# A change to a kernel

A Trainium2 kernel in raw Bass. Each change is traced through the code before it is run; then its result is given, and at the end why.

## The inputs

From the reference program:

~~~python
D_MODEL = 1024
BATCH = 1
SEQ = 256
DEPTH = 2
HEAD_DIM = 64
SWA_Q_HEADS = 8
SWA_KV_HEADS = 2
SWA_G = SWA_Q_HEADS // SWA_KV_HEADS
DSA_Q_HEADS = 8
DSA_KV_HEADS = 1
DSA_G = DSA_Q_HEADS // DSA_KV_HEADS
IDX_HEADS = 8
IDX_DIM = 32
TOPK_MAX = 256
WINDOW = 128
BLOCK = 128
ROPE_THETA = 10000.0
PLE_DIM = 256
MIX_WIDTH = (SWA_Q_HEADS + DSA_Q_HEADS) * HEAD_DIM
D_FF = -(-(8 * D_MODEL) // (3 * 256)) * 256
DN_ALPHA = (2 * DEPTH) ** 0.25
DN_BETA = (8 * DEPTH) ** -0.25
LN_EPS = 1e-5
NEG = -1e30
IN_SIZES = (SWA_Q_HEADS * HEAD_DIM, SWA_KV_HEADS * HEAD_DIM, SWA_KV_HEADS * HEAD_DIM,
            DSA_Q_HEADS * HEAD_DIM, DSA_KV_HEADS * HEAD_DIM, DSA_KV_HEADS * HEAD_DIM,
            IDX_HEADS * IDX_DIM, IDX_DIM, IDX_HEADS)
IN_COLS = sum(IN_SIZES)
MEM_LEN = 256
MLA_HEADS = 8
MLA_NOPE = 64
MLA_ROPE = 32
MLA_V = 64
MLA_Q_RANK = 384
MLA_KV_RANK = 256
ROPE_BASE = 10000.0
NSA_HEADS = 8
NSA_KV_HEADS = 2
NSA_GROUP = NSA_HEADS // NSA_KV_HEADS
NSA_DH = 64
def setup_inputs(seed=0):
    out = dict(first_inputs(seed))
    for name, value in second_inputs(seed + 1).items():
        if name != "x":
            out[name + "_2"] = value
    return out
def setup_inputs(seed=0):
    import zlib
    import numpy as np
    out = dict(_drawn_inputs(seed))
    spreads = {}
    factors = {'attn_sinks': 8.0,
     'idx_k_g': 7.342,
     'idx_k_b': 8.0,
     'ln_in_g_2': 2.711,
     'ln_mem_g_2': 8.0,
     'ln_mem_b_2': 5.586,
     'mla_cq_g_2': 8.0,
     'mla_ckv_g_2': 8.0,
     'nsa_pe_k_2': 8.0,
     'nsa_w1_k_2': 3.11,
     'nsa_b1_k_2': 8.0,
     'nsa_w2_k_2': 3.294,
     'nsa_pe_v_2': 8.0,
     'nsa_b1_v_2': 8.0,
     'ffn_conv_b_2': 6.466}
    for name, (base, spread) in spreads.items():
        noise = np.random.default_rng([zlib.crc32(name.encode()), seed]).standard_normal(out[name].shape)
        drawn = base * np.exp(spread * noise) if base else spread * noise
        out[name] = __import__('jax').numpy.asarray(drawn.astype(out[name].dtype))
    for name, factor in factors.items():
        out[name] = (out[name] * factor).astype(out[name].dtype)
    return out
~~~

## The kernel

This version passes the check below. Parts that the changes do not touch are left out, as marked.

~~~python
from contextlib import ExitStack
import math
import numpy as np
import concourse.bass as bass
from concourse import mybir
F32 = mybir.dt.float32
F32R = mybir.dt.float32r
I32 = mybir.dt.int32
ALU = mybir.AluOpType
ACT = mybir.ActivationFunctionType
AX = mybir.AxisListType
P = 128
S = 256
NT = S // P
D = 1024
KD = D // P
L = 2
TC = 256
FF = 2816
FS = FF // TC
H = 8
DH = 64
# ... lines 23 to 31 left out
IN1_ORDER = (6, 5, 3, 4, 0, 1, 2)
CQ, CKV, KR, NQ, KC, KSL, VSL, KWN, VWN, GL, IN2 = 0, 384, 640, 672, 1184, 1440, 1568, 1696, 1824, 1952, 1976
QR, KVR = 384, 256
# ... lines 35 to 40 stand in the diff
def constants():
# ... lines 42 to 57 left out
    out = {
        "ident": np.eye(P), "causal": causal, "band": band, "alibi": alibi.reshape(P, H * S),
        "cmpbias": cmp.reshape(P, NT * H * (NC + 1)), "valid": valid,
# ... lines 61 to 66 stand in the diff
        return a.rearrange("(k p) n -> p k n", p=P)
    def ffn(block, l, gate, up, down):
# ... lines 69 to 74 left out
        for s in range(1, FS):
# ... lines 76 to 85 stand in the diff
            tiles.append(((1, "pg", l, k), rows(w["w_pg"][l])[:, :, k * TC:(k + 1) * TC]))
        gu = rows(w["w_gu"][l])
        ffn(1, l, gu[:, :, 0:FF], gu[:, :, FF:2 * FF], rows(w["w_down"][l]))
    for l in range(L):
        for k in range(8):
            tiles.append(((2, "in", l, k), rows(w["w_in_2"][l])[:, :, k * TC:min((k + 1) * TC, IN2)]))
        for k in range(2):
            tiles.append(((2, "uq", l, k), rows(w["mla_w_uq_2"][l])[:, :, k * 384:(k + 1) * 384]))
# ... lines 94 to 101 stand in the diff
        ffn(2, l, up[:, :, FF:2 * FF], up[:, :, 0:FF], rows(w["ffn_w_down_2"][l]))
    return tiles, {key: c for c, (key, _) in enumerate(tiles)}
# ... lines 104 to 116 left out
def build(nc, w, c, out):
# ... lines 118 to 123 stand in the diff
        def sb(name, shape, dt=F32):
            return ctx.enter_context(nc.sbuf_tensor(name, [P] + shape, dt))
        def sem(name):
            return ctx.enter_context(nc.semaphore(name))
        with nc.sbuf_tensor("raw", [P, NL, 2048], F32) as raw:
            pass
        wlo = sb("wlo", [NL, 2048], F32R)
        whi = sb("whi", [NW, 2048], F32R)
        xtok = sb("xtok", [NT, D])
        sy = sb("sy", [2, 2048])
        xhi = sb("xhi", [KD, S], F32R)
        xlo = sb("xlo", [KD, S], F32R)
        gb = sb("gb", [2, D])
        r1 = sb("r1", [4096])
        r2 = sb("r2", [4608])
# ... lines 139 to 144 stand in the diff
        band = sb("band", [S])
# ... lines 146 to 167 left out
        memhi = sb("memhi", [KD, S], F32R)
        memlo = sb("memlo", [KD, S], F32R)
# ... lines 170 to 187 left out
        psw = ctx.enter_context(nc.psum_tensor("psw", [P, 4, 512], F32))
        psa = ctx.enter_context(nc.psum_tensor("psa", [P, 4, 512], F32))
# ... lines 190 to 192 left out
        tile_done = sem("tile_done")
# ... lines 194 to 199 left out
        gb_loaded = sem("gb_loaded")
# ... lines 201 to 210 left out
        x_ready = sem("x_ready")
        act_turned = sem("act_turned")
        act_hi = sem("act_hi")
        act_ready = sem("act_ready")
# ... lines 215 to 236 left out
        o_ready = sem("o_ready")
# ... lines 238 to 243 left out
        mem_loaded = sem("mem_loaded")
# ... lines 245 to 268 left out
        cmp_turned = sem("cmp_turned")
# ... lines 270 to 276 stand in the diff
        xexp_done = sem("xexp_done")
# ... lines 278 to 282 left out
        prow = r3[:, 0:5 * P].rearrange("p (j c) -> p j c", j=5)
# ... lines 284 to 290 stand in the diff
        proj1 = r1[:, 0:NT * IN1].rearrange("p (t c) -> p t c", t=NT)
        roped = r2[:, 0:NT * 13 * P].rearrange("p (t c) -> p t c", t=NT)
        omix = r2[:, 0:NT * D].rearrange("p (t c) -> p t c", t=NT)
        headT = r3[:, 0:13 * S].rearrange("p (b s) -> p b s", b=13)
# ... lines 295 to 301 stand in the diff
        proj2 = r1[:, 0:NT * IN2].rearrange("p (t c) -> p t c", t=NT)
        qm = r2[:, 0:NT * H * MD].rearrange("p (t c) -> p t c", t=NT)
# ... lines 304 to 320 left out
        xkT = r1[:, 0:2048].rearrange("p (k s) -> p k s", k=KD)
        xvt = r1[:, 2048:4096].rearrange("p (t d) -> p t d", t=NT)
# ... lines 323 to 329 left out
        def tile_view(buf, n, i):
            ap = tiles[i][1]
            kt, cols = ap.shape[1], ap.shape[2]
            return buf[:, i % n, 0:kt * cols].rearrange("p (k c) -> p k c", k=kt)
# ... lines 334 to 336 left out
        def bank2(ps, b):
# ... lines 338 to 345 stand in the diff
            return ap.unsqueeze(2).broadcast_to([P, ap.shape[1], n])
        norms = {}
# ... lines 348 to 374 stand in the diff
        last_tiles = []
        for l in range(L):
# ... lines 377 to 385 stand in the diff
        const_dmas = [(causal[:], c["causal"]), (band[:], c["band"])]
        for l in range(L):
# ... lines 388 to 414 left out
        block = ctx.enter_context(nc.Block())
        @block.sync
        def _(sp):
            for t in range(NT):
                sp.dma_start(xtok[:, t, :], w["x"][0, t * P:(t + 1) * P, :]).then_inc(x_loaded, 16)
# ... lines 420 to 450 stand in the diff
                    for dst, src in angle_dmas:
                        sp.dma_start(dst, src).then_inc(angles_loaded, 16)
                if i >= 2:
                    for dst, src, loaded in small[0:8]:
# ... lines 455 to 460 stand in the diff
                i = ti[key]
                if i in pool_tiles:
                    pe.wait_ge(lo_pool, sum(1 for x in pool_tiles if x <= i))
                else:
                    pe.wait_ge(lo_ready, i + 1 - sum(1 for x in pool_tiles if x <= i))
                return tile_view(whi, NW, ti[key]), tile_view(wlo, NL, ti[key])
            def product(o, lh, ll, rh, rl, first, last):
                pe.matmul(o, lh, rh, start=first, stop=False)
                pe.matmul(o, lh, rl, start=False, stop=False)
                return pe.matmul(o, ll, rh, start=False, stop=last)
            def by_tokens(key, outs, ah, al, ready=None):
                wh, wl = take(key)
                kt = wh.shape[1]
                for t in range(NT):
                    for k in range(kt):
                        if ready is not None and t == 0 and k % 2 == 0:
                            pe.wait_ge(act_ready, 4 * turn[ready] + k // 2 + 1)
                        tok = slice(t * P, (t + 1) * P)
                        ins = product(outs[t], ah[:, k, tok], al[:, k, tok], wh[:, k, :], wl[:, k, :],
                                      k == 0, k == kt - 1)
                    if key in part and t == 0:
                        ins.then_inc(part_done, 1)
                ins.then_inc(tile_done, 1)
            def by_features(key, bank, ah, al, ready=None):
                wh, wl = take(key)
                kt = wh.shape[1]
                for ch in range(TC // P):
                    for k in range(kt):
                        if ready is not None and ch == 0 and k % 2 == 0:
                            pe.wait_ge(act_ready, 4 * turn[ready] + k // 2 + 1)
                        cols = slice(ch * P, (ch + 1) * P)
                        ins = product(bank[:, ch, :], wh[:, k, cols], wl[:, k, cols], ah[:, k, :], al[:, k, :],
                                      k == 0, k == kt - 1)
                ins.then_inc(tile_done, 1)
# ... lines 495 to 502 left out
            def norm_turns(key, ps, src=xtok):
                pe.wait_ge(x_ready, NT * (norms[key]["n"] + 1))
                turns(src, ps)
            def p_turns(l, bank):
                pe.wait_ge(p_loaded, 16 * (l + 1))
                for kk in range(2):
                    for t in range(NT):
# ... lines 510 to 515 stand in the diff
                for i in range(first, first + count + 2):
                    if i < first + count:
                        u, hf = divmod(i, 2)
                        kind, t = units[u][2:]
# ... lines 520 to 523 left out
                        for b in range(2):
                            for a in range(2):
                                h = a * 4 + hf * 2 + b
# ... lines 527 to 544 stand in the diff
                    if first <= i - 1 < first + count:
                        n = i - 1
                        u, hf = divmod(n, 2)
                        kind, t = units[u][2:]
# ... lines 549 to 587 left out
            for l in range(L):
                pe.wait_ge(p_ready, l + 1)
                wh, wl = take((1, "pp", l, 0))
                for k4 in range(4):
# ... lines 592 to 597 left out
                    ins.then_inc(pp_part if k4 < 3 else tile_done, 1)
                x_in = (1, "in", 0) if l == 0 else (1, "2", l - 1)
                norm_turns(x_in, psa)
                for q, k in enumerate(IN1_ORDER):
# ... lines 602 to 605 left out
                    cols = min(TC, IN1 - k * TC)
# ... lines 607 to 613 stand in the diff
# ... lines 614 to 658 left out
                for k in range(4):
                    bank = bank2(psw, k)
# ... lines 661 to 668 left out
            for l in range(L):
                x_in = (2, "in", 0) if l == 0 else (2, "3", l - 1)
                for k in range(8):
                    if k >= 4:
                        pe.wait_ge(proj2_ready, 8 * l + k - 3)
                    cols = min(TC, IN2 - k * TC)
# ... lines 675 to 685 stand in the diff
# ... lines 686 to 789 left out
                pe.wait_ge(o_ready, unit0(2, l) + 6)
                turns(omix, psw)
# ... lines 792 to 814 stand in the diff
                            ins = pe.matmul(psw[:, 2 * t + h // 2, (h % 2) * S:(h % 2 + 1) * S],
                                            xqT[:, 2 * h + kk, t * P:(t + 1) * P], xkT[:, 2 * h + kk, :],
# ... lines 817 to 842 left out
        def _(act):
            nxt = [0]
            def split(i):
# ... lines 846 to 848 left out
                nc.scalar.activation(tile_flat(whi, NW, i), tile_flat(raw, NL, i), ACT.Copy).then_inc(hi_ready, 1)
            def serve(key):
                while nxt[0] <= min(ti[key] + NW, n_tiles - 1):
                    split(nxt[0])
                    nxt[0] += 1
            def turned_hi(key, ps, hi=xhi):
                for b in range(4):
                    act.wait_ge(act_turned, 4 * turn[key] + b + 1)
                    nc.scalar.activation(hi[:, 2 * b:2 * b + 2, :], bank2(ps, b), ACT.Copy).then_inc(act_hi, 1)
# ... lines 858 to 863 stand in the diff
                for i in range(first, first + count + 1):
                    if i < first + count:
                        u, hf = divmod(i, 2)
                        kind, t = units[u][2:]
# ... lines 868 to 873 left out
                        for b in range(2):
                            for a in range(2):
                                h = a * 4 + hf * 2 + b
                                ins = nc.scalar.activation(soft[:, u % 2, h, 0:nk], soft[:, u % 2, h, 0:nk], ACT.Exp,
# ... lines 878 to 883 stand in the diff
                            act.wait_ge(pt_done, m + 1)
                            if m >= 4:
# ... lines 886 to 891 stand in the diff
            split(2)
            nxt[0] = 3
            for l in range(L):
                for k4 in range(4):
                    if k4 < 3:
                        act.wait_ge(pp_part, 3 * l + k4 + 1)
                    else:
                        act.wait_ge(tile_done, ti[(1, "pp", l, 0)] + 1)
                    nc.scalar.activation(ple[:, :, k4 * TC:(k4 + 1) * TC], bank2(psw, k4),
                                         ACT.Copy).then_inc(pp_ready, 1)
# ... lines 902 to 906 left out
                for q, k in enumerate(IN1_ORDER):
                    cols = min(TC, IN1 - k * TC)
                    act.wait_ge(tile_done, ti[(1, "in", l, k)] + 1)
# ... lines 910 to 915 stand in the diff
                        nc.scalar.activation(pcol[:, j, 0:n], psa[:, 2 + j // 4, (j % 4) * P:(j % 4) * P + n], ACT.Copy)
# ... lines 917 to 941 left out
                for s in range(FS + 1):
                    f = FS * l + s
                    if s < FS:
# ... lines 945 to 947 left out
                        act.wait_ge(tile_done, ti[(1, "g", l, s)] + 1)
# ... lines 949 to 951 left out
                    if s == FS and l + 1 < L:
                        p_high(l + 1, 2 * ((l + 1) * FS % 2))
                    if s >= 1:
                        serve((1, "d", l, s - 1))
            for l in range(L):
                turned_hi((2, "in", 0) if l == 0 else (2, "3", l - 1), psw)
                for k in range(8):
                    cols = min(TC, IN2 - k * TC)
                    act.wait_ge(tile_done, ti[(2, "in", l, k)] + 1)
# ... lines 961 to 968 stand in the diff
# ... lines 969 to 975 left out
                for j in range(2):
                    act.wait_ge(tile_done, ti[(2, "uq", l, j)] + 1)
# ... lines 978 to 1005 left out
                for b in range(4):
                    act.wait_ge(mla_turned, 8 * l + b + 5)
                    nc.scalar.activation(mkT[0:MD, 2 * b:2 * b + 2, :], bank2(psa, b)[0:MD], ACT.Copy).then_inc(mla_ready, 1)
# ... lines 1009 to 1012 left out
                nc.scalar.activation(pcT, psa[:, 0, :].rearrange("p (j q) -> p j q", j=4), ACT.Copy).then_inc(cmp_pT, 1)
                attention(2, l)
# ... lines 1015 to 1033 stand in the diff
                    serve((2, "xq", l, k))
# ... lines 1035 to 1073 left out
        def _(dve):
# ... lines 1075 to 1080 left out
            def serve(key):
                while nxt[0] <= min(ti[key] + NW, n_tiles - 1):
                    if nxt[0] not in pool_tiles:
                        split(nxt[0])
                    nxt[0] += 1
            def norm(key, x, chunks, before=lambda t: None):
                nm = norms[key]
                for t in range(NT):
                    before(t)
                    dve.drain()
                    v.bn_aggr(meanvar[:, t, :], stats[:, t, 0:chunks, :])
                    dve.drain()
                    v.tensor_scalar(vare[:, t:t + 1], meanvar[:, t, 1:2], LN_EPS, None, ALU.add).then_inc(ln_var, 1)
                    if t == 0:
                        dve.wait_ge(gb_loaded, 32 * (nm["n"] + 1))
                    v.scalar_tensor_tensor(out=x[:, t, :], in0=x[:, t, :], scalar=meanvar[:, t, 0:1],
                                           in1=nm["place"][:, 0, :], op0=ALU.subtract, op1=ALU.mult)
                    dve.wait_ge(ln_rstd, NT * nm["n"] + t + 1)
                    dve.drain()
                    v.scalar_tensor_tensor(out=x[:, t, :], in0=x[:, t, :], scalar=rstd[:, t:t + 1],
                                           in1=nm["place"][:, 1, :], op0=ALU.mult, op1=ALU.add).then_inc(x_ready, 1)
            def half_stats(x, t):
                for half in range(2):
                    v.bn_stats(stats[:, t, half, :], x[:, t, half * 512:(half + 1) * 512])
            def turned_lo(key, ps, hi=xhi, lo=xlo):
                for b in range(4):
                    dve.wait_ge(act_hi, 4 * turn[key] + b + 1)
                    ks = slice(2 * b, 2 * b + 2)
                    v.tensor_tensor(lo[:, ks, :], bank2(ps, b), hi[:, ks, :].bitcast(F32),
                                    ALU.subtract).then_inc(act_ready, 1)
# ... lines 1111 to 1155 left out
            def residual_norm(keys, norm_key):
                def piece(k, ts, ps):
# ... lines 1158 to 1163 left out
                for k in range(3):
                    dve.wait_ge(tile_done, ti[keys[k]] + 1)
# ... lines 1166 to 1172 stand in the diff
                    piece(3, slice(t, t + 1), residual_banks(keys[3])[t].unsqueeze(1))
                norm(norm_key, xtok, 4, last)
            def ffn_norm(block, l, norm_key, join):
                key = (block, "d", l, FS - 1)
                def last(t):
                    if t == 0:
                        dve.wait_ge(part_done, part[key])
# ... lines 1180 to 1234 left out
            for l in range(L):
# ... lines 1236 to 1241 left out
                for q, k in enumerate(IN1_ORDER):
# ... lines 1243 to 1267 left out
                    if q == 2:
                        for t in range(NT):
# ... lines 1270 to 1272 left out
                            rope(x, cos32[:, t, :], sin32[:, t, :], a, b, [
                                (roped[:, t, 10 * P:12 * P].rearrange("p (h d) -> p h d", h=8), lambda z: z[:, 0:8, :]),
# ... lines 1275 to 1280 stand in the diff
                            x = proj1[:, t, QB:QB + 576].rearrange("p (h d) -> p h d", h=9)
                            a = t1[:, 0:576].rearrange("p (h d) -> p h d", h=9)
                            b = t2[:, 0:576].rearrange("p (h d) -> p h d", h=9)
                            rope(x, cos64[:, t, :], sin64[:, t, :], a, b, [
                                (roped[:, t, 5 * P:9 * P].rearrange("p (r a d) -> p a r d", a=2, d=DH),
                                 lambda z: z[:, 0:8, :].rearrange("p (a r) d -> p a r d", a=2)),
                                (roped[:, t, 9 * P:10 * P].rearrange("p (h d) -> p h d", h=2),
                                 lambda z: z[:, 8:9, :].broadcast_to([P, 2, DH]))]).then_inc(qkb_roped, 1)
# ... lines 1289 to 1318 left out
                def finish(u, kind, t):
# ... lines 1320 to 1322 left out
                    v.reciprocal(rden[:, u % 2, :], den[:, u % 2, :])
# ... lines 1324 to 1330 stand in the diff
                turned_lo((1, "mix", l), psw)
# ... lines 1332 to 1375 left out
            for l in range(L):
                turned_lo((2, "in", 0) if l == 0 else (2, "3", l - 1), psw)
                for k in range(8):
                    serve((2, "in", l, k))
                    if k == 2:
# ... lines 1381 to 1401 left out
# ... lines 1402 to 1412 stand in the diff
                    v.tensor_copy(cT_hi[:, ks, :], ctmp[:, ks, :])
# ... lines 1414 to 1497 left out
                def finish2(u, kind, t):
# ... lines 1499 to 1505 stand in the diff
                        return
# ... lines 1507 to 1510 left out
                    v.tensor_tensor(omix[:, t, 512:1024], omix[:, t, 512:1024], otmp[:], ALU.add).then_inc(o_ready, 1)
# ... lines 1512 to 1523 stand in the diff
                    dve.wait_ge(xs_done, NT * l + t + 1)
# ... lines 1525 to 1574 left out
        def _(pool):
            g = nc.gpsimd
            def norm_scale(key):
                for t in range(NT):
# ... lines 1579 to 1586 stand in the diff
                                        tile_flat(whi, NW, i).bitcast(F32), ALU.subtract).then_inc(lo_pool, 1)
# ... lines 1588 to 1590 left out
            pool.wait_ge(tables_ready, 1)
# ... lines 1592 to 1597 stand in the diff
                t2 = pt[:, 2:4, :].rearrange("p a b -> p (a b)")[:, 384:1024].rearrange("p (h d) -> p h d", h=10)
                for t in range(NT):
# ... lines 1600 to 1607 left out
# ... lines 1608 to 1613 stand in the diff
                if l == L - 1:
                    norm_scale((2, "in", 0))
                low_parts(ti[(1, "d", l, FS - 1)])
# ... lines 1617 to 1624 stand in the diff
# ... lines 1625 to 1627 left out
                for e in range(2):
# ... lines 1629 to 1635 stand in the diff
                low_parts(ti[(2, "d", l, FS - 1)])
# ... lines 1637 to 1660 left out
~~~

## The check

Each version is built for the chip and then run in the instruction-level simulator with its race detector on. The run must end, and the outputs must be finite and agree with the reference within bounds. A version can fail by a data race, a semaphore race, a deadlock, NaN or inf, wrong values, a read of memory that it has not written, or a refusal by the build. The simulator fills memory that was never written with NaN and refuses most reads of bytes that still belong to an earlier tile.

## Change 1, to the kernel above

~~~diff
--- before.py
+++ after.py
@@ -35,6 +35,8 @@
 NC = 15
 MD = 96
 KVW = 160
+SLOTS1 = (0, 1, 2, 3, 4, 5, 6, 7)
+SLOTS2 = (0, 1, 2, 4, 6, 7, 8, 10)
 NL = 5
 NW = 3
 SWA, DSA, SLC, WIN, MLA = "swa", "dsa", "slc", "win", "mla"
@@ -61,6 +63,8 @@
         "inv": np.broadcast_to(inv, (P, 32)), "mcos": np.cos(ang), "msin": np.sin(ang),
     }
     return {k: np.ascontiguousarray(v, dtype=np.float32) for k, v in out.items()}
+def during_attention(block, l):
+    return [(block - 1, 4 * l + k) for k in range(4)]
 def plan_tiles(w):
     tiles = []
     def rows(a):
@@ -76,10 +80,14 @@
             gu(s)
             d(s - 1)
         d(FS - 1)
+    def memory_tiles(block, l):
+        for lm, k in during_attention(block, l):
+            tiles.append(((2, "kv", lm, k), rows(w["xa_wkv_2"][lm])[:, :, k * TC:(k + 1) * TC]))
     for l in range(L):
         tiles.append(((1, "pp", l, 0), rows(w["w_pp"][l])))
         for k in IN1_ORDER:
             tiles.append(((1, "in", l, k), rows(w["w_in"][l])[:, :, k * TC:min((k + 1) * TC, IN1)]))
+        memory_tiles(1, l)
         for k in range(4):
             tiles.append(((1, "o", l, k), rows(w["w_o"][l])[:, :, k * TC:(k + 1) * TC]))
         for k in range(4):
@@ -94,8 +102,8 @@
         tiles.append(((2, "ukv", l, 0), rows(w["mla_w_ukv_2"][l])))
         tiles.append(((2, "w1", l, 0), rows(w["nsa_w1_k_2"][l])))
         tiles.append(((2, "w1", l, 1), rows(w["nsa_w1_v_2"][l])))
-        for name, key, n in (("out", "w_out_2", 4), ("kv", "xa_wkv_2", 8), ("xq", "xa_wq_2", 4),
-                             ("xo", "xa_wo_2", 4)):
+        memory_tiles(2, l)
+        for name, key, n in (("out", "w_out_2", 4), ("xq", "xa_wq_2", 4), ("xo", "xa_wo_2", 4)):
             for k in range(n):
                 tiles.append(((2, name, l, k), rows(w[key][l])[:, :, k * TC:(k + 1) * TC]))
         up = rows(w["ffn_w_up_2"][l])
@@ -118,6 +126,11 @@
     tiles, ti = plan_tiles(w)
     units, chunk0 = plan_units()
     n_tiles = len(tiles)
+    slots = {1: SLOTS1, 2: SLOTS2}
+    def memory_slot(block, l, step):
+        if step not in slots[block]:
+            return None
+        return 16 * (block - 1) + 8 * l + slots[block].index(step)
     def unit0(block, l):
         return next(u for u, x in enumerate(units) if x[0] == block and x[1] == l)
     with ExitStack() as ctx:
@@ -139,6 +152,7 @@
         r3 = sb("r3", [4096])
         rt = sb("rt", [2048])
         pt = sb("pt", [4, 512])
+        plo = sb("plo", [512], F32R)
         rr = sb("rr", [2560], F32R)
         ident = sb("ident", [P])
         causal = sb("causal", [S])
@@ -270,7 +284,10 @@
         cmp_pT = sem("cmp_pT")
         cmp_pv = sem("cmp_pv")
         cmp_o = sem("cmp_o")
-        kv_ready = sem("kv_ready")
+        kv_part = sem("kv_part")
+        kv_staged = sem("kv_staged")
+        kv_stored = sem("kv_stored")
+        kv_loaded = sem("kv_loaded")
         xq_ready = sem("xq_ready")
         xs_done = sem("xs_done")
         xmax_done = sem("xmax_done")
@@ -284,7 +301,7 @@
         angs = r3[:, 1024:1024 + 6 * NT * 32].rearrange("p (j c) -> p j c", j=6)
         iscore = r3[:, 13 * S:13 * S + NT * S].rearrange("p (t k) -> p t k", t=NT)
         dmask = r2[:, NT * 13 * P:NT * 13 * P + NT * S].rearrange("p (t k) -> p t k", t=NT)
-        memory = r2[:, 0:NT * D].rearrange("p (t d) -> p t d", t=NT)
+        memory = sy[:, 1, :].rearrange("p (t d) -> p t d", t=NT)
         gb2 = r3[:, 0:2 * D].rearrange("p (i d) -> p i d", i=2)
         gbm = r3[:, 2 * D:4 * D].rearrange("p (i d) -> p i d", i=2)
         soft = sy[:].rearrange("p b (h k) -> p b h k", h=H)
@@ -295,7 +312,9 @@
         relu = sy[:, 1, :].rearrange("p (h k) -> p h k", h=H)
         ple = rt[:].rearrange("p (t d) -> p t d", t=NT)
         ptok = pt[:, 0, :].rearrange("p (t d) -> p t d", t=NT)
-        pT_hi, pT_lo = memhi[:, 0:2, :], memlo[:, 0:2, :]
+        pT_hi = rr[:, 2048:2560].rearrange("p (k s) -> p k s", k=2)
+        pT_lo = plo[:].rearrange("p (k s) -> p k s", k=2)
+        stage = [r1[:, 3584:4096].rearrange("p (b c) -> p b c", b=2), gb[:, 1, 512:1024].rearrange("p (b c) -> p b c", b=2)]
         hidh = rr[:, 0:1024].rearrange("p (b c s) -> p b c s", b=2, c=2)
         hidl = rr[:, 1024:2048].rearrange("p (b c s) -> p b c s", b=2, c=2)
         alibi = rt[:].rearrange("p (h k) -> p h k", h=H)
@@ -338,8 +357,7 @@
             return ps[:, b, :].rearrange("p (t c) -> p t c", t=2)
         def residual_banks(key):
             k = key[3]
-            split_tile = k == 3 and key in part
-            return [bank2(psw, k)[:, 0, :], bank2(psa, 0)[:, 1, :] if split_tile else bank2(psw, k)[:, 1, :]]
+            return [bank2(psw, k)[:, 0, :], bank2(psa, 0)[:, 1, :] if k == 3 else bank2(psw, k)[:, 1, :]]
         def bc(ap, n):
             return ap.unsqueeze(1).broadcast_to([P, n, ap.shape[1]])
         def bci(ap, n):
@@ -348,27 +366,27 @@
         def add_norm(key, g, b, place=gb):
             norms[key] = dict(n=len(norms), g=g, b=b, place=place)
         add_norm((1, "in", 0), w["ln_in_g"], w["ln_in_b"])
+        add_norm((2, "mem", 0), w["ln_mem_g_2"], w["ln_mem_b_2"], gbm)
         for l in range(L):
             add_norm((1, "1", l), w["ln1_g"][l], w["ln1_b"][l])
             add_norm((1, "2", l), w["ln2_g"][l], w["ln2_b"][l])
         add_norm((2, "in", 0), w["ln_in_g_2"], w["ln_in_b_2"], gb2)
-        add_norm((2, "mem", 0), w["ln_mem_g_2"], w["ln_mem_b_2"], gbm)
         for l in range(L):
             add_norm((2, "1", l), w["ln1_g_2"][l], w["ln1_b_2"][l])
             add_norm((2, "2", l), w["ln2_g_2"][l], w["ln2_b_2"][l])
             add_norm((2, "3", l), w["ln3_g_2"][l], w["ln3_b_2"][l])
-        gb_before = {0: [(1, "in", 0)]}
+        gb_before = {0: (1, "in", 0), 3: (2, "mem", 0)}
         for l in range(L):
-            gb_before[ti[(1, "in", l, IN1_ORDER[6])]] = [(1, "1", l)]
-            gb_before[ti[(1, "g", l, 2)]] = [(1, "2", l)]
-            gb_before[ti[(2, "kv", l, 1)]] = [(2, "1", l)]
-            gb_before[ti[(2, "xo", l, 0)]] = [(2, "2", l)]
-            gb_before[ti[(2, "g", l, 3)]] = [(2, "3", l)]
-        gb_before[ti[(1, "g", 1, 4)]] = [(2, "in", 0), (2, "mem", 0)]
-        turn_keys = [(1, "in", 0)]
+            gb_before[ti[(1, "in", l, IN1_ORDER[6])]] = (1, "1", l)
+            gb_before[ti[(1, "g", l, 2)]] = (1, "2", l)
+            gb_before[ti[(2, "xq", l, 1)]] = (2, "1", l)
+            gb_before[ti[(2, "xo", l, 0)]] = (2, "2", l)
+            gb_before[ti[(2, "g", l, 3)]] = (2, "3", l)
+        gb_before[ti[(1, "g", 1, 4)]] = (2, "in", 0)
+        turn_keys = [(1, "in", 0), (2, "mem", 0)]
         for l in range(L):
             turn_keys += [(1, "mix", l), (1, "1", l)] + ([(1, "2", l)] if l + 1 < L else [])
-        turn_keys += [(2, "in", 0), (2, "mem", 0)]
+        turn_keys += [(2, "in", 0)]
         for l in range(L):
             turn_keys += [(2, "mix", l), (2, "1", l), (2, "xa", l), (2, "2", l)] + ([(2, "3", l)] if l + 1 < L else [])
         turn = {key: e for e, key in enumerate(turn_keys)}
@@ -377,9 +395,11 @@
             last_tiles += [(1, "o", l, 3), (1, "d", l, FS - 1)]
         for l in range(L):
             last_tiles += [(2, "out", l, 3), (2, "xo", l, 3), (2, "d", l, FS - 1)]
-        part = {key: q + 1 for q, key in enumerate(x for x in last_tiles if x[1] != "out")}
-        pool_tiles = [1, 2] + [ti[key] + q for key in last_tiles if key[1] != "out" for q in (2, 3)]
-        pool_tiles = [i for i in pool_tiles if i < n_tiles]
+        part = {key: q + 1 for q, key in enumerate(last_tiles)}
+        pool_tiles = [1, 2] + [ti[key] + q for key in last_tiles for q in (2, 3)]
+        pool_tiles += [ti[(2, "kv", l, k)] + NW for l in range(L) for k in range(8)]
+        pool_tiles = sorted(i for i in pool_tiles if i < n_tiles)
+        kv_halves = nc.dram_tensor("kv_halves", (L * 8 * 2, P, TC), F32, kind="Internal").ap()
         angle_dmas = [(inv[:], c["inv"])]
         angle_dmas += [(pos_i[:, t:t + 1], w["positions"][0, t * P:(t + 1) * P].rearrange("(p o) -> p o", o=1))
                        for t in range(NT)]
@@ -420,31 +440,39 @@
             sp.dma_start(ident[:], c["ident"]).then_inc(ident_loaded, 16)
             def load_gb(key):
                 x = norms[key]
-                if x["place"] is not gb:
+                if x["place"] is gb2:
                     sp.wait_ge(x_ready, NT * (norms[(1, "1", 1)]["n"] + 1))
-                elif x["n"]:
+                elif x["place"] is gb and x["n"]:
                     sp.wait_ge(x_ready, NT * x["n"])
                 sp.dma_start(x["place"][:, 0, :], x["g"].partition_broadcast(P)).then_inc(gb_loaded, 16)
                 sp.dma_start(x["place"][:, 1, :], x["b"].partition_broadcast(P)).then_inc(gb_loaded, 16)
             small = [(dst, src, consts_loaded) for dst, src in const_dmas]
             small += [(dst, src, params_loaded) for dst, src in param_dmas]
             for i in range(n_tiles):
-                for norm_key in gb_before.get(i, []):
-                    if tiles[i][0][1] == "kv":
-                        sp.wait_ge(o_ready, unit0(2, tiles[i][0][2]) + 6)
-                    load_gb(norm_key)
+                key = tiles[i][0]
+                if key[1] == "xq" and key[3] == 1:
+                    l = key[2]
+                    sp.wait_ge(o_ready, unit0(2, l) + 6)
+                    sp.wait_ge(kv_stored, 16 * 8 * (L + l + 1))
+                    load_gb(gb_before[i])
+                    mine = kv_halves[16 * l:16 * (l + 1)]
+                    sp.dma_start(xkT, mine[0:8].rearrange("n p s -> p n s")).then_inc(kv_loaded, 16)
+                    for t in range(NT):
+                        sp.dma_start(xvt[:, t, :].rearrange("p (k c) -> p k c", k=4),
+                                     mine[8 + t:16:2].rearrange("k p c -> p k c")).then_inc(kv_loaded, 16)
+                elif i in gb_before:
+                    load_gb(gb_before[i])
                 if i >= NL:
                     sp.wait_ge(tile_done, i - NL + 1)
-                key = tiles[i][0]
                 if key == (1, "d", 1, FS - 1):
                     sp.wait_ge(hid_ready, FS + 5)
                     sp.dma_start(rt[:], c["alibi"]).then_inc(alibi_loaded, 16)
-                if key == (1, "g", 1, 5):
+                if i == 2:
                     for t in range(NT):
                         sp.dma_start(memory[:, t, :], w["mem_2"][0, t * P:(t + 1) * P, :]).then_inc(mem_loaded, 16)
                 if key[1] == "pp":
                     if key[2] >= 1:
-                        sp.wait_ge(x_ready, NT * 2 * key[2])
+                        sp.wait_ge(x_ready, NT * (norms[(1, "1", key[2] - 1)]["n"] + 1))
                     sp.dma_start(ptok, w["p"][key[2], 0].rearrange("(t p) d -> p t d", p=P)).then_inc(p_loaded, 16)
                 sp.dma_start(tile_view(raw, NL, i), tiles[i][1]).then_inc(tile_loaded[i % NL], 16)
                 if i == 0:
@@ -455,6 +483,7 @@
                         sp.dma_start(dst, src).then_inc(loaded, 16)
                     small = small[8:]
             sp.wait_ge(stored, 16 * NT)
+            sp.wait_ge(kv_stored, 16 * 16 * L)
         @block.tensor
         def _(pe):
             def take(key):
@@ -510,6 +539,23 @@
                         ins = pe.transpose(psw[:, bank, kk * S + t * P:kk * S + (t + 1) * P],
                                            ptok[:, t, kk * P:(kk + 1) * P], ident[:])
                 ins.then_inc(p_turned, 1)
+            def memory_half(n):
+                key, half = (2, "kv", n // 16, n // 2 % 8), n % 2
+                if half == 0:
+                    wh, wl = take(key)
+                else:
+                    wh, wl = tile_view(whi, NW, ti[key]), tile_view(wlo, NL, ti[key])
+                if n:
+                    pe.wait_ge(kv_staged, n)
+                piece = slice(half * P, (half + 1) * P)
+                for k in range(KD):
+                    if key[3] < 4:
+                        ins = product(psa[:, 3, 0:TC], wh[:, k, piece], wl[:, k, piece], memhi[:, k, :],
+                                      memlo[:, k, :], k == 0, k == KD - 1)
+                    else:
+                        ins = product(psa[:, 3, 0:TC], memhi[:, k, piece], memlo[:, k, piece], wh[:, k, :],
+                                      wl[:, k, :], k == 0, k == KD - 1)
+                ins.then_inc(tile_done if half else kv_part, 1)
             def attention(block, l, qT, kT, v, ready=lambda kind, t: None):
                 first = 2 * unit0(block, l)
                 count = 2 * sum(1 for x in units if x[0] == block and x[1] == l)
@@ -527,18 +573,21 @@
                                 ins = pe.matmul(psw[:, 2 * (i % 2) + a, b * S:b * S + nk],
                                                 qT(kind, h, t), kT(kind, h, nk), start=True, stop=True)
                         ins.then_inc(scores_done, 1)
+                    n = memory_slot(block, l, i - first)
+                    if n is not None:
+                        memory_half(n)
                     if i - 2 >= first:
                         n = i - 2
                         u, hf = divmod(n, 2)
                         kind, t = units[u][2:]
                         pe.wait_ge(pt_ready, chunk0[n + 1])
-                        if hf == 0 and u >= 2:
-                            pe.wait_ge(o_ready, u - 1)
+                        if hf == 0 and u >= 1:
+                            pe.wait_ge(o_ready, u)
                         blk = [(b, a, kb) for b in range(2) for a in range(2) for kb in range(t + 1)]
                         for q, (b, a, kb) in enumerate(blk):
                             h = a * 4 + hf * 2 + b
                             m = chunk0[n] + q // 4
-                            ins = pe.matmul(psa[:, 2 + u % 2, h * DH:(h + 1) * DH],
+                            ins = pe.matmul(psa[:, 2, h * DH:(h + 1) * DH],
                                             pt[:, m % 4, (q % 4) * P:(q % 4 + 1) * P], v(kind, h, kb),
                                             start=(kb == 0), stop=(kb == t))
                         ins.then_inc(pv_done, 1)
@@ -607,7 +656,10 @@
                     bank = bank2(psw, q % 4)
                     by_tokens((1, "in", l, k), [bank[:, t, 0:cols] for t in range(NT)], xhi, xlo,
                               x_in if q == 0 else None)
+                    if l == 0 and q == 5:
+                        norm_turns((2, "mem", 0), psa, memory)
                 if l == 0:
+                    pe.wait_ge(act_ready, 4 * (turn[(2, "mem", 0)] + 1))
                     pe.wait_ge(params_loaded, 16 * n_param_dmas)
                     for j, n in enumerate(param_rows):
                         ins = pe.transpose(psa[:, 2 + j // 4, (j % 4) * P:(j % 4) * P + n], prow[0:n, j, :],
@@ -675,11 +727,7 @@
                     bank = bank2(psw, k % 4)
                     by_tokens((2, "in", l, k), [bank[:, t, 0:cols] for t in range(NT)], xhi, xlo,
                               x_in if k == 0 else None)
-                    if l == 0 and k == 5:
-                        norm_turns((2, "mem", 0), psa, memory)
                 pe.wait_ge(c_normed, l + 1)
-                if l == 0:
-                    pe.wait_ge(act_ready, 4 * (turn[(2, "mem", 0)] + 1))
                 for b in range(3):
                     for kk in range(2 if b < 2 else 1):
                         for t in range(NT):
@@ -792,23 +840,11 @@
                 for k in range(4):
                     by_tokens((2, "out", l, k), residual_banks((2, "out", l, k)), xhi, xlo,
                               (2, "mix", l) if k == 0 else None)
-                def memory_product(k):
-                    if k >= 4:
-                        pe.wait_ge(kv_ready, 8 * l + k - 3)
-                    bank = bank2(psa, k % 4)
-                    if k < 4:
-                        by_features((2, "kv", l, k), bank, memhi, memlo)
-                    else:
-                        by_tokens((2, "kv", l, k), [bank[:, t, :] for t in range(NT)], memhi, memlo)
-                for k in range(2):
-                    memory_product(k)
-                norm_turns((2, "1", l), psw)
-                for k in range(2, 8):
-                    memory_product(k)
+                norm_turns((2, "1", l), psa)
                 for k in range(4):
                     by_features((2, "xq", l, k), bank2(psw, k), xhi, xlo, (2, "1", l) if k == 0 else None)
                 pe.wait_ge(xq_ready, 4 * (l + 1))
-                pe.wait_ge(kv_ready, 8 * (l + 1))
+                pe.wait_ge(kv_loaded, 48 * (l + 1))
                 for t in range(NT):
                     for h in range(4):
                         for kk in range(2):
@@ -858,6 +894,16 @@
             def p_high(l, bank):
                 act.wait_ge(p_turned, l + 1)
                 nc.scalar.activation(pT_hi, bank2(psw, bank), ACT.Copy).then_inc(p_hi, 1)
+            def memory_store(n, place):
+                if n % 2:
+                    act.wait_ge(tile_done, ti[(2, "kv", n // 16, n // 2 % 8)] + 1)
+                else:
+                    act.wait_ge(kv_part, n // 2 + 1)
+                if n >= 2:
+                    act.wait_ge(kv_stored, 16 * (n - 1))
+                nc.scalar.activation(place, psa[:, 3, 0:TC], ACT.Copy).then_inc(kv_staged, 1)
+                act.wait_ge(kv_staged, n + 1)
+                act.dma_start(kv_halves[n], place).then_inc(kv_stored, 16)
             def attention(block, l):
                 first = 2 * unit0(block, l)
                 count = 2 * sum(1 for x in units if x[0] == block and x[1] == l)
@@ -878,6 +924,9 @@
                                                            bias=nmx[:, u % 2, h:h + 1], scale=1.0,
                                                            accum_out=den[:, u % 2, h:h + 1])
                         ins.then_inc(exp_done, 1)
+                    half = memory_slot(block, l, i - first)
+                    if half is not None:
+                        memory_store(half, stage[block - 1][:, half % 2, :])
                     if i - 1 >= first:
                         n = i - 1
                         for m in range(chunk0[n], chunk0[n + 1]):
@@ -886,6 +935,8 @@
                                 owner = max(x for x in range(len(chunk0) - 1) if chunk0[x] <= m - 4)
                                 act.wait_ge(pv_done, owner + 1)
                             nc.scalar.activation(pt[:, m % 4, :], psa[:, m % 2, :], ACT.Copy).then_inc(pt_ready, 1)
+                    if half is not None and half % 2:
+                        serve((2, "kv", half // 16, half // 2 % 8))
             split(0)
             p_high(0, 0)
             split(1)
@@ -910,6 +961,8 @@
                     nc.scalar.activation(proj1[:, :, k * TC:k * TC + cols], bank2(psw, q % 4)[:, :, 0:cols],
                                          ACT.Copy).then_inc(proj_ready, 1)
                     serve((1, "in", l, k))
+                    if l == 0 and q == 5:
+                        turned_hi((2, "mem", 0), psa, memhi)
                 if l == 0:
                     act.wait_ge(params_turned, 1)
                     for j, n in enumerate(param_rows):
@@ -961,8 +1014,6 @@
                     nc.scalar.activation(proj2[:, :, k * TC:k * TC + cols], bank2(psw, k % 4)[:, :, 0:cols],
                                          ACT.Copy).then_inc(proj2_ready, 1)
                     serve((2, "in", l, k))
-                    if l == 0 and k == 5:
-                        turned_hi((2, "mem", 0), psa, memhi)
                 for b in range(3):
                     act.wait_ge(c_turned, 3 * l + b + 1)
                     for kk in range(2 if b < 2 else 1):
@@ -1015,19 +1066,7 @@
                 turned_hi((2, "mix", l), psw)
                 for k in range(4):
                     serve((2, "out", l, k))
-                def memory_evac(k):
-                    act.wait_ge(tile_done, ti[(2, "kv", l, k)] + 1)
-                    if k < 4:
-                        nc.scalar.activation(xkT[:, 2 * k:2 * k + 2, :], bank2(psa, k % 4), ACT.Copy).then_inc(kv_ready, 1)
-                    else:
-                        nc.scalar.activation(xvt[:, :, (k - 4) * TC:(k - 3) * TC], bank2(psa, k % 4),
-                                             ACT.Copy).then_inc(kv_ready, 1)
-                    serve((2, "kv", l, k))
-                for k in range(2):
-                    memory_evac(k)
-                turned_hi((2, "1", l), psw)
-                for k in range(2, 8):
-                    memory_evac(k)
+                turned_hi((2, "1", l), psa)
                 for k in range(4):
                     act.wait_ge(tile_done, ti[(2, "xq", l, k)] + 1)
                     nc.scalar.activation(xqT[:, 2 * k:2 * k + 2, :], bank2(psw, k), ACT.Copy).then_inc(xq_ready, 1)
@@ -1166,7 +1205,7 @@
                     piece(k, slice(0, NT), bank2(psw, k))
                     serve(keys[k])
                 def last(t):
-                    if t == 0 and keys[3] in part:
+                    if t == 0:
                         dve.wait_ge(part_done, part[keys[3]])
                     else:
                         dve.wait_ge(tile_done, ti[keys[3]] + 1)
@@ -1275,6 +1314,11 @@
                                 (roped[:, t, 12 * P:13 * P].rearrange("p (h d) -> p h d", h=4),
                                  lambda z: z[:, 8:9, :].broadcast_to([P, 4, 32]))]).then_inc(qki_roped, 1)
                             dve.drain()
+                    if l == 0 and q == 3:
+                        dve.wait_ge(mem_loaded, 16 * NT)
+                        norm((2, "mem", 0), memory, 2, lambda t: half_stats(memory, t))
+                    if l == 0 and q == 5:
+                        turned_lo((2, "mem", 0), psa, memhi, memlo)
                     if q == 4:
                         dve.wait_ge(proj_ready, 7 * l + 4)
                         for t in range(NT):
@@ -1324,7 +1368,7 @@
                     dve.drain()
                     c0 = 0 if kind == SWA else H * DH
                     v.tensor_tensor(omix[:, t, c0:c0 + H * DH].rearrange("p (h d) -> p h d", h=H),
-                                    psa[:, 2 + u % 2, :].rearrange("p (h d) -> p h d", h=H),
+                                    psa[:, 2, :].rearrange("p (h d) -> p h d", h=H),
                                     bci(rden[:, u % 2, :], DH), ALU.mult).then_inc(o_ready, 1)
                 sc = DH ** -0.5
                 attention(1, l, mask, {SWA: sc, DSA: sc}, finish, top)
@@ -1402,11 +1446,6 @@
                         dve.drain()
                         v.tensor_tensor(krope[:, :, 0:16], tm[0], tm[1], ALU.subtract)
                         v.tensor_tensor(krope[:, :, 16:32], tm[2], tm[3], ALU.add)
-                    if l == 0 and k == 3:
-                        dve.wait_ge(mem_loaded, 16 * NT)
-                        norm((2, "mem", 0), memory, 2, lambda t: half_stats(memory, t))
-                    if l == 0 and k == 5:
-                        turned_lo((2, "mem", 0), psa, memhi, memlo)
                 for b in range(3):
                     dve.wait_ge(c_v, 3 * l + b + 1)
                     ks = slice(2 * b, min(2 * b + 2, 5))
@@ -1499,7 +1538,7 @@
                     rd = rden[:, u % 2, :]
                     v.reciprocal(rd, den[:, u % 2, :])
                     dve.drain()
-                    ps = psa[:, 2 + u % 2, :].rearrange("p (h d) -> p h d", h=H)
+                    ps = psa[:, 2, :].rearrange("p (h d) -> p h d", h=H)
                     if kind == MLA:
                         v.tensor_tensor(omix[:, t, 0:512].rearrange("p (h d) -> p h d", h=H), ps, bci(rd, DH),
                                         ALU.mult).then_inc(o_ready, 1)
@@ -1512,12 +1551,8 @@
                 attention(2, l, mask2, {SLC: DH ** -0.5, WIN: DH ** -0.5, MLA: MD ** -0.5}, finish2)
                 turned_lo((2, "mix", l), psw)
                 residual_norm([(2, "out", l, k) for k in range(4)], (2, "1", l))
+                turned_lo((2, "1", l), psa)
                 serve((2, "out", l, 3))
-                for k in range(2):
-                    serve((2, "kv", l, k))
-                turned_lo((2, "1", l), psw)
-                for k in range(2, 8):
-                    serve((2, "kv", l, k))
                 for k in range(4):
                     serve((2, "xq", l, k))
                 for t in range(NT):
@@ -1579,8 +1614,8 @@
                     pool.wait_ge(ln_var, NT * norms[key]["n"] + t + 1)
                     g.tensor_tensor(rstd[:, t:t + 1], vare[:, t:t + 1], mhalf[:, t:t + 1],
                                     ALU.pow).then_inc(ln_rstd, 1)
-            def low_parts(c):
-                for i in (c + 2, c + 3):
+            def low_parts(c, after=(2, 3)):
+                for i in [c + q for q in after]:
                     if i < n_tiles:
                         pool.wait_ge(hi_ready, i + 1)
                         g.tensor_tensor(tile_flat(wlo, NL, i), tile_flat(raw, NL, i),
@@ -1592,6 +1627,8 @@
             for l in range(L):
                 pool.wait_ge(ki_var, l + 1)
                 g.tensor_tensor(rstd[:, 0:NT], vare[:, 0:NT], mhalf[:, 0:NT], ALU.pow).then_inc(ki_rstd, 1)
+                if l == 0:
+                    norm_scale((2, "mem", 0))
                 pool.wait_ge(proj_ready, 7 * (l + 1))
                 pool.wait_ge(p_ready, l + 1)
                 t1 = pt[:, 1:3, :].rearrange("p a b -> p (a b)")[:, 0:640].rearrange("p (h d) -> p h d", h=10)
@@ -1608,6 +1645,8 @@
                     g.tensor_tensor(roped[:, t, 4 * P:5 * P].rearrange("p (h d) -> p h d", h=2),
                                     t1[:, 8:10, :], t2[:, 8:10, :], ALU.add).then_inc(qka_roped, 1)
                     pool.drain()
+                for lm, k in during_attention(1, l):
+                    low_parts(ti[(2, "kv", lm, k)], (NW,))
                 norm_scale((1, "1", l))
                 low_parts(ti[(1, "o", l, 3)])
                 norm_scale((1, "2", l))
@@ -1617,8 +1656,6 @@
             for l in range(L):
                 pool.wait_ge(c_var, l + 1)
                 g.tensor_tensor(rstdc[:], varc[:], mhalf[:], ALU.pow).then_inc(c_rstd, 1)
-                if l == 0:
-                    norm_scale((2, "mem", 0))
                 pool.wait_ge(proj2_ready, 8 * l + 5)
                 for t in range(NT):
                     ins = g.tensor_copy(nqp[:, t, :].rearrange("p (r g d) -> p g r d", r=4, g=2),
@@ -1629,7 +1666,10 @@
                     ins = g.tensor_copy(kdup[:, :, :, e, :],
                                         proj2[:, :, KC:KC + 256].rearrange("p t (q d) -> p t q d", q=4))
                 ins.then_inc(kd_ready, 1)
+                for lm, k in during_attention(2, l):
+                    low_parts(ti[(2, "kv", lm, k)], (NW,))
                 norm_scale((2, "1", l))
+                low_parts(ti[(2, "out", l, 3)])
                 norm_scale((2, "2", l))
                 low_parts(ti[(2, "xo", l, 3)])
                 norm_scale((2, "3", l))
~~~

### Trace

1. Hunks in order.
- SLOTS1, SLOTS2, `during_attention`, `memory_tiles`: kv tiles move from after `out` into each attention, 4 per layer and block.
- `memory_slot`: numbers half tiles n = 0..31.
- `plo`: 2 KiB per partition. `kv_ready` becomes `kv_part`, `kv_staged`, `kv_stored`, `kv_loaded`.
- `memory` moves to `sy[:, 1]`; pT_hi and pT_lo move to `rr` and `plo`; `stage` lies in `r1[:, 3584:4096]` or `gb[:, 1, 512:1024]`.
- `residual_banks`, `part`, `pool_tiles`: `out` joins the split tiles, and kv+NW tiles go to Pool.
- Norm and turn order: memory becomes second. DRAM `kv_halves` is added.
- SP: gb, memory, p and kv loads, and final waits.
- PE: `memory_half` in psa bank 3; pv only in bank 2; `o_ready` wait tightened; memory turns at q 5; norm "1" of block 2 turns through psa.
- ACT: `memory_store`; `memory_evac` removed. DVE: memory norm at q 3, kv serves removed. Pool: matching `norm_scale` and `low_parts`.

2. Half numbering. Block 1 has 4 units, so 8 halves; ACT runs steps 0..8 and PE 0..9, and SLOTS1 ends at 7. Block 2 has 6 units, so 12 halves; SLOTS2 ends at 10. Both engines meet each slot. Block 1 l=0 gives n 0..7, which is kv layer 0 k 0..3; l=1 gives n 8..15; block 2 gives n 16..31, layer 1. These keys match `during_attention`.

3. Tile splits. Block 1 l=0: pp is 0, in is 1..7, kv 8..11, o 12..15. Kv+NW is 11..14, o3+2 and o3+3 are 17 and 18. DVE's input loop serves through 7+3 = 10, then `serve` at o0 skips 11..14 and splits 15. Pool runs 11..14, then 17, 18, ascending like the sorted list, so `lo_pool` counts agree. ACT serves each kv tile after its odd half, having waited on `tile_done`. In block 2, Pool takes kv3, out0, out1, out2, then xq1 and xq2; DVE takes out3, xq0, xq3.

4. Are memory norm counts right? Norm n=1: PE waits `x_ready` 4; the DVE norm waits `gb_loaded` 64; Pool runs it after `ki_rstd` and before its rope. Turn index 1 stands between (1,in,0) and (1,mix,0) on all three engines. psa is free at q 5, since q 0 waited for all four `act_ready` values. gbm is r3[2048:4096]; head transposes follow PE's wait on this norm. These order correctly, provided the left-out ki norm precedes q 3; its line is not printed.

5. `gb_loaded`: at i=3 the gbm load has no wait, so four DMAs of one semaphore may be in flight while norm 0 waits for 32. The Trainium skill's DMA page warns that later completions can fill such a count. The version before had the same shape: (2,"in",0) and (2,"mem",0) were loaded back to back, with the first wait at 32*(n+1), and it passed. The hazard is real on silicon, but that precedent weakens it as the first failure reported.

6. `kv_stored`: n=2 waits 16*(2-1) = 16 with stores 0 and 1 possibly in flight. This has the same form as step 5, both on ACT's queue, and the same doubt holds.

7. PE attention deadlock? At step i PE issues scores i, then half n waits `kv_staged` n, made at ACT's preceding slot after an exp. That store precedes the `pt` copies there and needs PE's earlier half and, from n=2, the `kv_stored` count of earlier stores. DVE's loop is left out; no cycle appears in printed lines.

8. psa bank 3. After n=0, `kv_staged` n protects it, and finish reads only bank 2. The first half of each attention depends on left-out evacuations in lines 614 to 658 and 686 to 789; undecided.

9. Block 2 load. `kv_stored` 16*8*3 = 384 covers layer 0 and all gb stage reads; l=1 waits 512. One K load and two V loads give 48. K halves are [features, 256 tokens]; V slice 8+t:16:2 gives four [tokens, 256] pieces. Layouts fit. `o_ready` unit0+6 frees proj2 before the DMA into r1. For out3, t=1 goes to psa bank 0, and the turns into psa wait for the norm that read it.

10. Reuse of the block 1 stage. IN1 is 1704, so proj1 ends at 3408, below 3584. IN2 is 1976, so `proj2 = r1[:, 0:NT * IN2]` ends at 3952. Token tile t=1 starts at 1976: k=6 writes r1 3512..3767, and k=7 writes 3768..3951. Stage slot 0 is 3584..3839 and slot 1 is 3840..4095. Both overlap proj2.

11. Who waits for the last stage reads? In block 1 l=1, `act.dma_start(kv_halves[n], place)` reads slot 0 for n=14 and slot 1 for n=15. ACT at n=15 waits 16*14, meant to cover stores 0..13. The next ACT wait on this semaphore is at n=16, value 240, inside block 2's attention. Before it, ACT has executed `nc.scalar.activation(proj2[:, :, k * TC:k * TC + cols], ...)` for k=0..7.

12. Can another engine close it? `kv_stored` is new, so its uses are all in the diff. SP waits on it only at (2,"xq",l,1), after block 2's attention, and at the end. PE waits on `kv_staged`, which counts the copy into the stage, not the DMA's read. Pool and DVE have no such wait. ACT's program order does not order a DMA's completion: the skill's DMA page gives only the completion semaphore for that. The FFN between them is time, not an edge.

13. Is the gb stage equally open? No: SP waits for all stores of that layer before `load_gb`, and that closes it. The r1 stage has no counterpart.

14. Weighing. Steps 10 to 12 give a read of r1 by stores 14 and 15 and an ACT write of the same bytes that no printed wait orders, on every schedule. The shared counts of steps 5 and 6 are a second candidate, with a passing precedent. Real time would probably leave values right, so the race detector would be what objects. The forecast is a data race at the first proj2 writes over the stage, k=6 and k=7.

Verdict before the run: it fails with a data race (chance of passing: 27 in 100).

### Result

The version failed with a semaphore race.

~~~text
SemaphoreRace: SP (I-74) increments semaphore 114:gb_loaded from 32 to 48 and is not ordered after DVE (I-14417)'s wait for it >= 32, which can be met by SP (I-55) (incremented it to 16), SP (I-56) (incremented it to 32) and also by SP (I-56) (incremented it to 32) and this update: on hardware the wait may pass after either.
~~~

## Trying a fix

Step 5 found it: SP I-74 raises gb_loaded from 32 to 48 while DVE I-14417's wait for 32, meant for I-55 and I-56, may count it. Each gb load must follow the previous pair's completion. Step 6's kv_stored and step 11's missing wait need the same care.

~~~diff
--- before.py
+++ after.py
@@ -441,4 +441,6 @@
             def load_gb(key):
                 x = norms[key]
+                if x["n"]:
+                    sp.wait_ge(gb_loaded, 32 * x["n"])
                 if x["place"] is gb2:
                     sp.wait_ge(x_ready, NT * (norms[(1, "1", 1)]["n"] + 1))
@@ -900,8 +902,8 @@
                 else:
                     act.wait_ge(kv_part, n // 2 + 1)
-                if n >= 2:
-                    act.wait_ge(kv_stored, 16 * (n - 1))
                 nc.scalar.activation(place, psa[:, 3, 0:TC], ACT.Copy).then_inc(kv_staged, 1)
                 act.wait_ge(kv_staged, n + 1)
+                if n:
+                    act.wait_ge(kv_stored, 16 * n)
                 act.dma_start(kv_halves[n], place).then_inc(kv_stored, 16)
             def attention(block, l):
@@ -1012,4 +1014,6 @@
                     cols = min(TC, IN2 - k * TC)
                     act.wait_ge(tile_done, ti[(2, "in", l, k)] + 1)
+                    if l == 0 and k == 6:
+                        act.wait_ge(kv_stored, 16 * 8 * L)
                     nc.scalar.activation(proj2[:, :, k * TC:k * TC + cols], bank2(psw, k % 4)[:, :, 0:cols],
                                          ACT.Copy).then_inc(proj2_ready, 1)
~~~

Every later gb_loaded increment now follows the increments an earlier wait counted. Store n starts after stores 0 to n-1 completed, so kv_stored is exact and copy n+1 finds its slot free. The wait for 256 before k=6 closes the overlap with proj2. Each new wait needs only DMAs already issued, so no cycle arises. The remaining risk is psa bank 3 at each attention's first half, and left-out uses of the moved buffers. Chance of passing: 70 in 100.

The patched version deadlocked.

~~~text
DeadlockException: Deadlock detected!
simulate(): machine quiescent with 42 timeline(s) still parked — deadlock:
  core 0 I-1000: parked on DeviceAcquire { device: Engine { engine: PE, component: WAIT_STAGE }, role: OTHER, parts: DeviceParts { mask: 65535, mode: 0 } }
  core 0 I-1001: parked on DeviceAcquire { device: Engine { engine: PE, component: WAIT_STAGE }, role: OTHER, parts: DeviceParts { mask: 65535, mode: 0 } }
  core 0 I-1002: parked on DeviceAcquire { device: Engine { engine: PE, component: WAIT_STAGE }, role: OTHER, parts: DeviceParts { mask: 65535, mode: 0 } }
  core 0 I-1003: parked on DeviceAcquire { device: Engine { engine: PE, component: WAIT_STAGE }, role: OTHER, parts: DeviceParts { mask: 65535, mode: 0 } }
  core 0 I-1004: parked on DeviceAcquire { device: Engine { engine: PE, component: WAIT_STAGE }, role: OTHER, parts: DeviceParts { mask: 65535, mode: 0 } }
[cut]
~~~

### A second try, on top of the first

The gb_loaded race no longer shows; a deadlock it hid does. The cut message names only PE instructions queued behind a wait, so the rest is likely. At i=7 SP loads gb for (1,"1",0), which the change made norm 2, and waits x_ready 4: the memory norm must finish. DVE runs that norm at q 3. Its left-out serve for tile 4, likely placed before it, reaches 4+NW = 7, and tile 7 is loaded only after SP's wait. SP and DVE then wait for each other, and PE stops at the memory turns. The memory norm reads gbm, not gb, so SP needs only the previous norm that reads gb: x_ready 2, as before the change. The same rule serves every gb load; moving the norm would depend on left-out lines.

~~~diff
--- before.py
+++ after.py
@@ -446,5 +446,6 @@
                     sp.wait_ge(x_ready, NT * (norms[(1, "1", 1)]["n"] + 1))
                 elif x["place"] is gb and x["n"]:
-                    sp.wait_ge(x_ready, NT * x["n"])
+                    past = max(y["n"] for y in norms.values() if y["place"] is gb and y["n"] < x["n"])
+                    sp.wait_ge(x_ready, NT * (past + 1))
                 sp.dma_start(x["place"][:, 0, :], x["g"].partition_broadcast(P)).then_inc(gb_loaded, 16)
                 sp.dma_start(x["place"][:, 1, :], x["b"].partition_broadcast(P)).then_inc(gb_loaded, 16)
~~~

For norm 2 the wait becomes x_ready 2, so tile 7 loads and DVE reaches the memory norm. SP's wait for gb_loaded 64 still puts the increment to 80 after those counted by the memory norm's wait. Only (2,"1",0) changes besides, to 12, and its o_ready wait, which stands before it, is met only later than x_ready 14 anyway. The attention phases have not been shown to run yet: psa bank 3, DVE's left-out loop and the moved buffers may hide another fault. Chance of passing: 66 in 100.

The patched version passed the check.

The passing run confirms that the `gb_loaded` race and the deadlock are gone; a chip was not tried. The patch cures both, but gives up having two `kv_halves` stores in flight. The `kv_stored` waits, and the one before `proj2`, were not tested alone. "Each gb load must follow the previous pair's completion" is too strong: following the wait would also do. The second cause guessed where DVE's left-out serve stands.

## Why change 1 failed

By the rule for counted waits, an increment that a wait did not count is safe when ordered after that wait or after the increments it counted. Before the change, `sp.wait_ge(x_ready, NT * x["n"])` put the next gb load after norm 0's wait.

The deadlock has its own rule: of the norms, a buffer's reload needs to wait only for those that read that buffer, and a wait for any other norm is unsafe where that norm itself needs a load that SP issues later.

A chip can be harmed by the race. The Trainium skill's DMA page says that early engine completions of a later DMA can fill an earlier one's count, so norm 0 could read a gain or bias not fully landed.

The trace in hindsight. Step 5 found the place, then ranked it below the forecast: "that precedent weakens it as the first failure reported". A pass elsewhere was taken as evidence that the checker would let the shape through. The old pair went out late, behind `x_ready` for (1,"1",1), likely before DVE reached its wait, though no run shows why it went unreported. At i=3 there is neither that wait nor a `tile_done` wait, since NL is 5.

Step 4 said "These order correctly" of the memory norm, with one proviso about the ki norm. It did not follow the new norm number into SP's wait at i=7, where the deadlock lay.

Step 6 transferred "the same doubt" to `kv_stored`, a new semaphore with no precedent. For n=2, its wait for 16 can be filled by stores 0 and 1 together. The patched version waits for all earlier stores before each new one.

The forecast's finding, stores 14 and 15 reading r1 while ACT writes proj2, is closed there by a wait for 256 before k=6. Whether the checker would have reported either was not run.

To carry over. When a DMA load moves earlier and shares a counting semaphore, check that each of its increments is ordered after every wait that the earlier increments alone were meant to meet, or after those increments. Do not excuse an unordered one because a similar pair once passed. When a numbered sequence gains an early member, recheck every wait computed from the numbers.
